# A change to a kernel

A Trainium2 kernel in Tile. Each change is traced through the code before it is run; then its result is given, and at the end why.

## The inputs

From the reference program:

~~~python
D_MODEL = 1024
BATCH = 1
SEQ = 256
DEPTH = 2
CTX_LEN = 256
GRID_W = 64
N_EVEN = (DEPTH + 1) // 2
N_ODD = DEPTH // 2
RMS_EPS = 1e-6
ADA_STD = 0.5 * D_MODEL ** -0.5
A_HEADS = 4
A_DK = 128
A_DV = 128
A_CHUNK = 64
A_WIDTH = A_HEADS * A_DV
B_GROUPS = 4
B_CH = 128
B_CHUNK = 128
B_WIDTH = B_GROUPS * B_CH
MIX_WIDTH = A_WIDTH + B_WIDTH
EVEN_IN = 3 * A_HEADS * A_DK + 2 * A_WIDTH + 2 * B_WIDTH
C_HEADS = 8
C_NOPE = 128
C_ROPE = 64
C_V = 128
C_QRANK = 384
C_KVRANK = 256
C_IN = C_QRANK + C_KVRANK + C_ROPE
Q_BLOCK = 128
ROPE_THETA = 10000.0
ATTN_SCALE = (C_NOPE + C_ROPE) ** -0.5
M_GROUPS = 4
M_PER_GROUP = 8
M_EXPERTS = M_GROUPS * M_PER_GROUP
M_TOPK = 2
M_FF = 512
M_ROWS = 256
kernel_name = 'hybrid_hgrn2_gmlp_mla_hmoe_dit'
_drawn_inputs = setup_inputs
def setup_inputs(seed: int = 0) -> dict:
    key = jax.random.key(seed)
    ks = iter(jax.random.split(key, 32))
    nrm = lambda shape, s: jax.random.normal(next(ks), shape, jnp.float32) * s
    gain = lambda shape: 1.0 + nrm(shape, 0.01)
    D = D_MODEL
    return {
        'x': nrm((BATCH, SEQ, D), 1.0),
        'c': nrm((BATCH, D), 1.0),
        'ctx': nrm((BATCH, CTX_LEN, D), 1.0),
        'c_ctx': nrm((D,), 1.0),
        'ada_w': nrm((DEPTH, D, 6 * D), ADA_STD),
        'ada_b': nrm((DEPTH, 6 * D), 0.01),
        'norm_mix_g': gain((DEPTH, D)),
        'norm_ffn_g': gain((DEPTH, D)),
        'ev_w_in': nrm((N_EVEN, D, EVEN_IN), D ** -0.5),
        'ev_lb_logits': nrm((N_EVEN + 1, A_HEADS * A_DK), 0.1),
        'ev_onorm_g': gain((N_EVEN, A_DV)),
        'ev_sgu_g': gain((N_EVEN, B_WIDTH)),
        'ev_w_s': nrm((N_EVEN, B_GROUPS, B_CHUNK, B_CHUNK), B_CHUNK ** -0.5),
        'ev_b_s': 1.0 + nrm((N_EVEN, B_GROUPS, B_CHUNK), 0.01),
        'ev_w_out': nrm((N_EVEN, MIX_WIDTH, D), MIX_WIDTH ** -0.5),
        'od_w_in': nrm((N_ODD, D, C_IN), D ** -0.5),
        'od_q_norm_g': gain((N_ODD, C_QRANK)),
        'od_w_uq': nrm((N_ODD, C_QRANK, C_HEADS * (C_NOPE + C_ROPE)), C_QRANK ** -0.5),
        'od_kv_norm_g': gain((N_ODD, C_KVRANK)),
        'od_w_ukv': nrm((N_ODD, C_KVRANK, C_HEADS * (C_NOPE + C_V)), C_KVRANK ** -0.5),
        'od_w_out': nrm((N_ODD, C_HEADS * C_V, D), (C_HEADS * C_V) ** -0.5),
        'moe_w_r1': nrm((DEPTH, D, M_GROUPS), D ** -0.5),
        'moe_b_r1': nrm((DEPTH, M_GROUPS), 0.01),
        'moe_w_r2': nrm((DEPTH, M_GROUPS, D, M_PER_GROUP), D ** -0.5),
        'moe_b_r2': nrm((DEPTH, M_GROUPS, M_PER_GROUP), 0.01),
        'moe_w_gu': nrm((DEPTH, M_EXPERTS, D, 2 * M_FF), D ** -0.5),
        'moe_w_dn': nrm((DEPTH, M_EXPERTS, M_FF, D), M_FF ** -0.5),
        'final_g': gain((D,)),
    }
def setup_inputs(seed=0):
    import zlib
    import numpy as np
    out = dict(_drawn_inputs(seed))
    spreads = {}
    factors = {'ctx': 2.858,
     'ada_b': 3.233,
     'norm_mix_g': 6.736,
     'norm_ffn_g': 5.628,
     'ev_lb_logits': 3.142,
     'ev_onorm_g': 8.0,
     'ev_sgu_g': 8.0,
     'ev_b_s': 8.0,
     'od_q_norm_g': 22.312,
     'od_kv_norm_g': 37.821,
     'moe_b_r1': 7.78,
     'moe_b_r2': 8.0,
     'final_g': 38.539}
    for name, (base, spread) in spreads.items():
        noise = np.random.default_rng([zlib.crc32(name.encode()), seed]).standard_normal(out[name].shape)
        drawn = base * np.exp(spread * noise) if base else spread * noise
        out[name] = __import__('jax').numpy.asarray(drawn.astype(out[name].dtype))
    for name, factor in factors.items():
        out[name] = (out[name] * factor).astype(out[name].dtype)
    return out
~~~

## The kernel

This version passes the check below. Parts that the changes do not touch are left out, as marked.

~~~python
from contextlib import ExitStack
import concourse.bass as bass
import concourse.tile as tile
from concourse import mybir
F32 = mybir.dt.float32
BF = mybir.dt.bfloat16
F32R = mybir.dt.float32r
I32 = mybir.dt.int32
AF = mybir.ActivationFunctionType
OP = mybir.AluOpType
AX = mybir.AxisListType
PSUM = bass.MemoryType.PSUM
DRAM = bass.MemoryType.DRAM
D = 1024
EPS = 1e-6
KC = 8
NE = 32
CAP = 64
MID = (4, 7)
GC = 2.0 * 0.7978845608028654 * 0.044715
def body(ctx, tc, I, out, dbg=None, stop=None):
    nc = tc.nc
    dbg = dbg or {}
    def open_wxa(l, n):
        wst = ExitStack()
        return wst, [wst.enter_context(tc.tile_pool(name=f"wxa{l}", bufs=n, side="right", reuse_waits="tile"))] * n
    consts = ctx.enter_context(tc.tile_pool(name="consts", bufs=1))
    wpa = ctx.enter_context(tc.tile_pool(name="wpa", bufs=2))
    wpb = ctx.enter_context(tc.tile_pool(name="wpb", bufs=2))
    dram = ctx.enter_context(tc.tile_pool(name="dram", bufs=1, space=DRAM))
    sm = ctx.enter_context(tc.tile_pool(name="sm", bufs=2))
    mm = nc.tensor.matmul
    tp = nc.tensor.transpose
    act = nc.scalar.activation
    V = nc.vector
# ... lines 36 to 39 left out
    xcp = ctx.enter_context(tc.tile_pool(name="xcp", bufs=1, reuse_waits="tile"))
    xx, xctx = consts.tile([128, 2, D], F32, name="xx"), xcp.tile([128, 2, D], F32, name="w")
    xs = [xx[:, 0], xx[:, 1], xctx[:, 0], xctx[:, 1]]
    for t in range(4):
        src = I["x"][0] if t < 2 else I["ctx"][0]
        nc.sync.dma_start(xs[t], src[(t % 2) * 128:(t % 2 + 1) * 128, :])
    iota = consts.tile([128, 128], F32, name="iota")
    nc.gpsimd.iota(iota, pattern=[[1, 128]], base=1, channel_multiplier=0, allow_small_or_imprecise_dtypes=True)
    ident = consts.tile([128, 128], F32, name="ident")
    nc.gpsimd.iota(ident, pattern=[[1, 128]], base=0, channel_multiplier=-1, allow_small_or_imprecise_dtypes=True)
    before = consts.tile([128, 128], BF, name="before")
    V.tensor_scalar(before, ident, 0.0, None, op0=OP.is_gt)
    V.tensor_scalar(ident, ident, 0.0, None, op0=OP.is_equal)
# ... lines 53 to 61 stand in the diff
        if bound:
            V.tensor_scalar(e, e, 1.0e19, None, op0=OP.min)
        act(e, e, AF.Ln, bias=1.0)
        act(e, e, AF.Exp, scale=-1.0)
    def rsqrt(ss, n, inv, base=None):
        v = sm.tile([128, 8], F32, name="rs_v", bufs=4)[:, :n]
        y = sm.tile([128, 8], F32, name="rs_y", bufs=6)[:, :n]
        a = sm.tile([128, 8], F32, name="rs_a", bufs=4)[:, :n]
        if base is None:
            V.tensor_scalar(v, ss, inv, EPS, op0=OP.mult, op1=OP.add)
        else:
            V.scalar_tensor_tensor(v, ss, inv, base, op0=OP.mult, op1=OP.add)
        act(y, v, AF.Ln)
        act(y, y, AF.Exp, scale=-0.5)
        V.tensor_tensor(a, y, y, op=OP.mult)
        V.tensor_tensor(a, a, v, op=OP.mult)
        V.tensor_scalar(a, a, -0.5, 1.5, op0=OP.mult, op1=OP.add)
        V.tensor_tensor(y, y, a, op=OP.mult)
# ... lines 80 to 82 left out
    def rstd_of(t, width, inv, junk=None):
        ss = sm.tile([128, 1], F32, name="ss", bufs=4)
        act(junk_of(width) if junk is None else junk, t, AF.Square, accum_out=ss)
# ... lines 86 to 88 left out
        (eng or V).tensor_tensor(L, src, H, op=OP.subtract)
    def mm3(out, lh, ll, rh, rl, start, stop):
        mm(out, lh, rh, start=start, stop=False, skip_group_check=True)
        mm(out, lh, rl, start=False, stop=False, skip_group_check=True)
        return mm(out, ll, rh, start=False, stop=stop, skip_group_check=True)
# ... lines 94 to 97 left out
    def spread(dst, rows, Q, tag):
        for c in range(2):
            p = Q(tag, (128, 4, 128))
            for j in range(4):
                mm(p[:, j, :], ident[0:8, 4 * c + j, None].to_broadcast([8, 128]), rows, start=True, stop=True)
            act(dst[:, 512 * c:512 * c + 512], p.rearrange("p j n -> p (j n)"), AF.Copy)
    class Router:
        def __init__(self, l, NT, rs, cp, Q, eng=nc.gpsimd):
            self.l, self.NT, self.Q = l, NT, Q
            self.hs = [None] * NT
            self.mod = None
            wr = self.wr = cp.tile([128, KC, 40], F32, name="wr")
            br = self.br = cp.tile([128, 40], F32, name="br")
            nc.gpsimd.memset(wr[:, :, 4:8], 0.0)
            nc.gpsimd.memset(br[:, 4:8], -1.0e38)
            eng.dma_start(wr[:, :, 0:4], I["moe_w_r1"][l].rearrange("(p k) g -> p k g", k=KC))
            for g in range(4):
                eng.dma_start(wr[:, :, 8 * g + 8:8 * g + 16], I["moe_w_r2"][l, g].rearrange("(p k) e -> p k e", k=KC))
            b1, b2 = I["moe_b_r1"][l], I["moe_b_r2"][l]
            eng.dma_start(br[:, 0:4], bass.AP(tensor=b1.tensor, offset=b1.offset, ap=[[0, 128], [1, 4]]))
            eng.dma_start(br[:, 8:40], bass.AP(tensor=b2.tensor, offset=b2.offset, ap=[[0, 128], [1, 32]]))
            fill = lambda t, pattern, base, cm: nc.gpsimd.iota(t, pattern=pattern, base=base, channel_multiplier=cm,
                                                               allow_small_or_imprecise_dtypes=True)
            self.io8 = cp.tile([128, 8], F32, name="io8")
            fill(self.io8, [[1, 8]], 0, 0)
            self.thr = rs.tile([128, 8], F32, name="thr")
            fill(self.thr, [[128, 8]], CAP, 0)
            self.cm = rs.tile([128, NT, 32], F32, name="cm")
            self.wsel = rs.tile([128, NT, 32], F32, name="wsel")
            self.nb = rs.tile([128, 32], F32, name="nb")
            self.nx = rs.tile([128, 1], I32, name="nx")
            self.Mb = rs.tile([128, NT, 32], BF, name="Mb")
            self.lg = cp.tile([128, NT, 40], F32, name="lg")
            self.v0 = cp.tile([128, NT], F32, name="v0")
# ... lines 132 to 155 left out
        def tile(self, t):
            cp, Q, c = self.cp, self.Q, t // 2
            ss = sm.tile([128, 1], F32, name="ss", bufs=4)
            act(junk_of(512), xs[t][:, 512:1024], AF.Square, accum_out=ss)
            rstd = rsqrt(ss, 1, 1.0 / D, self.v0[:, t:t + 1])
            xT = self.hp.tile([128, KC, 128], F32, name=self.hn, bufs=2)
            xv = xs[t].rearrange("t (p k) -> t k p", k=KC)
            for kk in range(2):
                p = Q("bt", (128, 4, 128))
                for k in range(4):
                    tp(p[:, k, :], xv[:, kk * 4 + k, :], ident)
                act(xT[:, kk * 4:kk * 4 + 4, :], p, AF.Copy)
            pl = Q("bt")
            for k in range(KC):
                mm(pl[:, 0:40], xT[:, k, :], self.wA[c][:, k, :], start=k == 0, stop=k == KC - 1)
            V.scalar_tensor_tensor(self.lg[:, t, :], pl[:, 0:40], rstd, self.bS[c], op0=OP.mult, op1=OP.add)
            return rstd
        def rows(self, t, rstd, hs, A=None, S=None):
# ... lines 174 to 189 left out
        def route(self, t0, t1):
            NT, cp, Q, lg, l = t1 - t0, self.cp, self.Q, self.lg[:, t0:t1], self.l
            ts = slice(t0, t1)
            def small(shape, name, dt=F32):
                return cp.tile([128, NT] + shape, dt, name=f"{name}{t0}")
# ... lines 195 to 225 left out
            cm = self.cm[:, ts]
            V.scalar_tensor_tensor(cm, prk[:, 0:NT, :], 1.0, Mb[:, ts], op0=OP.add, op1=OP.mult)
            ge = small([4], "gex")
            V.tensor_tensor(ge, lg[:, :, 0:4], m1[:, :, 0:1].to_broadcast([128, NT, 4]), op=OP.subtract)
            act(ge, ge, AF.Exp)
# ... lines 231 to 237 left out
            act(w2, w2, AF.Exp)
            V.tensor_scalar(w1, w2, 1.0, None, op0=OP.add)
            V.reciprocal(w1, w1)
            V.tensor_tensor(w1, w1, gs.to_broadcast([128, NT, 5]), op=OP.mult)
            V.tensor_tensor(w2, w1, w2, op=OP.mult)
            for h, w in ((hb, w1), (h2, w2)):
                src = h1 if h is hb else h2
                V.tensor_tensor(h.rearrange("p t g e -> p (t g) e"), src.rearrange("p t g e -> p (t g) e"),
                                w.rearrange("p t g -> p (t g)")[:, :, None].to_broadcast([128, NT * 5, 8]), op=OP.mult)
            V.tensor_tensor(fl(hw), fl(hb), fl(h2), op=OP.add)
            chosen(self.wsel[:, ts], hw)
        def blocks(self, cp, Q):
# ... lines 250 to 256 stand in the diff
            nxf = cp.tile([128, 1], F32, name="nxf")
            V.tensor_reduce(nxf, self.nb, axis=AX.X, op=OP.add)
            V.tensor_copy(self.nx, nxf)
    mark = {}
    def load(src, pool, eng=nc.sync):
        r = []
        for i in range(src.shape[0] // 512):
            w = pool.tile([128, 4, src.shape[1]], F32, name="w")
            mark["load"] = eng.dma_start(w, src[i * 512:(i + 1) * 512, :].rearrange("(k p) n -> p k n", p=128))
            r.append(w)
        return r
    mod = dram.tile([2, 6, 2, D], F32, name="mod")
    def even_layer(HL, main):
        pst = ExitStack()
        P = Ps(pst, "ps0", 4, 3, 1)
        W_in, W_out = I["ev_w_in"][0], I["ev_w_out"][0]
        rs = main.enter_context(tc.tile_pool(name="rs0", bufs=1, reuse_waits="tile"))
        ast = ExitStack()
        ap = ast.enter_context(tc.tile_pool(name="ada", bufs=1))
        with ExitStack() as st:
            ep = st.enter_context(tc.tile_pool(name="early", bufs=1))
            mp = st.enter_context(tc.tile_pool(name="mix0", bufs=1))
# ... lines 279 to 409 left out
            def proj(aH, aL, nxt, pre=None):
                w = ahead.pop(0)
                acc = [P("mm") for _ in range(4)]
                for k in range(KC):
                    if pre is not None:
                        pre(k)
                    WH = mp.tile([128, 512], F32R, name="WH", bufs=4)
                    WL = mp.tile([128, 512], F32R, name="WL", bufs=4)
# ... lines 418 to 428 left out
            gp = gst.enter_context(tc.tile_pool(name="gla", bufs=1, side="right", reuse_waits="tile"))
            lb = gp.tile([128, 512], F32, name="lb")
            olb = gp.tile([128, 512], F32, name="olb")
            with tc.issue_after(mark["load"].ins):
# ... lines 433 to 440 left out
                R = Router(0, 4, rs, ap, P, nc.sync)
# ... lines 442 to 471 left out
            def head_proj(h, nxt):
                w = ahead.pop(0)
                acc = [P("mm") for _ in range(4)]
                for k in range(KC):
                    WH = mp.tile([128, 512], F32R, name="WH", bufs=4)
                    WL = mp.tile([128, 512], F32R, name="WL", bufs=4)
# ... lines 478 to 495 left out
            def gla(h):
                qT, f, v = H.pop(h)
                hs = slice(h * 128, (h + 1) * 128)
# ... lines 499 to 507 left out
                qd, kd, kt, S, dec = {}, {}, {}, {}, {}
                for d in range(2):
# ... lines 510 to 525 left out
                    px = P("bt", (128, 4, 128))
# ... lines 527 to 545 left out
                for d in range(2):
                    S[d] = gp.tile([128, 7, 128], F32, name=f"S{d}")
# ... lines 548 to 574 left out
                pt = P("bt")
# ... lines 576 to 605 left out
            wst, wxa = open_wxa(0, 5)
            vp = st.enter_context(tc.tile_pool(name="gate0", bufs=1, reuse_waits="tile"))
# ... lines 608 to 633 left out
            for t in range(4):
                gu = vp.tile([128, 512], F32, name="gv", bufs=2)
                gelu(gu, zu[:, t, :])
                V.tensor_tensor(gu, gu, sv[:, t, :], op=OP.mult)
                pt = P("bt", (128, 4, 128))
# ... lines 639 to 643 left out
            for k in range(KC):
                cat_split(k)
                WH = mp.tile([128, 512], F32R, name="WH", bufs=4)
                WL = mp.tile([128, 512], F32R, name="WL", bufs=4)
# ... lines 648 to 652 left out
        with ExitStack() as st:
            cp = st.enter_context(tc.tile_pool(name="out0", bufs=1, reuse_waits="tile"))
            R.cp = R.hp = cp
            R.hn = "h2T"
            def residual(t, half, p):
                hs = slice(half * 512, (half + 1) * 512)
                if t % 2 == 0:
                    g_ = mod[0, 2, t // 2]
                    gates[half] = cp.tile([128, 512], F32, name="gate", bufs=2)
# ... lines 662 to 672 left out
            for t in range(4):
                c = t // 2
                if t % 2 == 0:
                    rows[c] = (bcast_row(cp, mod[0, 4, c], D, "rA"), bcast_row(cp, mod[0, 3, c], D, "rS"))
                acc = P("mm")
                for k in range(KC):
                    if t == 0:
                        WH.append(cp.tile([128, 512], F32R, name=f"WH{k}"))
                        WL.append(cp.tile([128, 512], F32R, name=f"WL{k}"))
                        split(w[k // 4][:, k % 4, :], WH[k], WL[k])
                    mm3(acc, tok(cH, k, t), tok(cL, k, t), WH[k], WL[k], k == 0, k == KC - 1)
                R.half(t)
                residual(t, 1, acc)
                rstd = R.tile(t)
                if t == 3:
                    R.route(0, 3)
                    R.route(3, 4)
                R.rows(t, rstd, HL.tile([128, 2, D], F32R, name=("hH0", "hL0", "hH1", "hL1")[t]), *rows[c])
            while adaq:
                ada_next()
        ast.close()
        pst.close()
        return wst, wxa, R
    def moe(R, wxa, nwb, out=None):
# ... lines 697 to 703 stand in the diff
                nc.gpsimd.dma_start(fgr, I["final_g"].rearrange("(k p) -> k p", p=128))
            wxb = st.enter_context(tc.tile_pool(name=f"wxb{l}", bufs=nwb, reuse_waits="tile"))
            n_load = 6 * NE
            if l == 0:
                turn = [wpb] * 2 + [wpa] * 2 + wxa + [wxb] * nwb
                turn = [turn[(i - n_load) % len(turn)] for i in range(len(turn))]
            else:
                turn = [wpb] * 2 + [wpa] * 2 + wxa + [xcp] + [wxb] * nwb
            loads = []
            def load_to(n):
                for i in range(len(loads), min(n, n_load)):
                    p, j = divmod(i, 12)
                    e, j, src = (2 * p + j // 4, j % 4, I["moe_w_gu"]) if j < 8 else (2 * p + (j - 8) // 2, j % 2, I["moe_w_dn"])
                    w = turn[i % len(turn)].tile([128, 2, D], F32, name="w")
                    if i >= n_load - 4:
                        c = (i - n_load + 4) // 2
                        v = w.rearrange("p k (h n) -> p (k h) n", h=2)
                        for e in range(2):
                            nc.sync.dma_start(v[:, 2 * e:2 * e + 2],
                                              src[l, NE - 2 + e, j * 256:(j + 1) * 256, c * 512:(c + 1) * 512]
                                              .rearrange("(k p) n -> p k n", p=128))
                        loads.append(v)
# ... lines 726 to 797 stand in the diff
                    cs_ = slice(c * 512, (c + 1) * 512)
                    for t in range(2):
                        mm(z[t][c], ident, xs[t][:, cs_], start=True, stop=False, skip_group_check=c == 0)
                    for k in range(4):
                        for par in range(2):
                            mm(py[c][64 * par:64 * par + 64, :], hT[par][:, k // 2, k % 2, :],
                               w[2 * c + k // 2][:, 2 * par + k % 2, :], start=k == 0, stop=k == 3)
                    y.append(yy[:, c])
                    V.scalar_tensor_tensor(y[c], py[c], ws, gate[0][:, cs_], op0=OP.mult, op1=OP.mult)
                    if c == 0:
                        y0 = mo.tile([128, 2, 512], F32R, name="y0")
                        split(y[0], y0[:, 0], y0[:, 1])
                for c in range(2):
                    cs_ = slice(c * 512, (c + 1) * 512)
                    for t in range(2):
                        if c:
                            mm(z[t][c], PT[:, t, :].bitcast(F32), y[c], start=False, stop=True)
                        else:
                            for part in range(2):
                                mm(z[t][c], PT[:, t, :], y0[:, part], start=False, stop=part == 1, skip_group_check=True)
                    for t in range(2):
                        ss = sm.tile([128, 1], F32, name="ss", bufs=4)
                        act(junk_of(512), z[t][c], AF.Square, accum_out=ss)
                        V.tensor_tensor(o[t][:, cs_], z[t][c], fg[:, cs_], op=OP.mult)
                        if c == 0:
                            V.tensor_scalar(v0[:, t:t + 1], ss, 1.0 / D, EPS, op0=OP.mult, op1=OP.add)
                            continue
                        rstd = rsqrt(ss, 1, 1.0 / D, v0[:, t:t + 1])
# ... lines 826 to 834 stand in the diff
                            mm(py[c][64 * par:64 * par + 64, :], hT[par][:, k // 2, k % 2, :],
                               w[2 * c + k // 2][:, 2 * par + k % 2, :], start=k == 0, stop=k == 3)
                    for i in range(2):
                        y = ys[:, i]
# ... lines 839 to 845 stand in the diff
                        y0 = mo.tile([128, 2, 512], F32R, name=f"y{i}")
                        split(y, y0[:, 0], y0[:, 1])
                        for t in (2 * i, 2 * i + 1):
                            cb = Q("ad")
# ... lines 850 to 857 stand in the diff
                        for c in range(2):
                            for par in range(2):
                                mm(py[c][64 * par:64 * par + 64, :], hT[par][:, k // 2, k % 2, :],
                                   w_[par][:, k % 2, c * 512:(c + 1) * 512], start=k == 0, stop=k == 3)
                y = [mo.tile([128, 2, 512], F32R, name=f"y{c}") for c in range(2)]
# ... lines 863 to 876 stand in the diff
                inc = small([32], "oinc0")
                V.tensor_copy(inc, nb)
                for i, sh in enumerate((1, 2, 4, 8, 16)):
                    nxt = small([32], f"oinc{(i + 1) % 2}")
                    V.tensor_copy(nxt[:, 0:sh], inc[:, 0:sh])
                    V.tensor_tensor(nxt[:, sh:32], inc[:, sh:32], inc[:, 0:32 - sh], op=OP.add)
                    inc = nxt
                sta = small([32], "osta")
                V.tensor_tensor(sta, inc, nb, op=OP.subtract)
                blk = small([1], "oblk")
                V.memset(blk, 0.0)
                with tc.For_i(0, n, 1):
                    oh, oh2 = small([32], "ooh"), small([32], "ooh2")
                    V.tensor_scalar(oh, sta, blk, None, op0=OP.is_le)
                    V.tensor_scalar(oh2, inc, blk, None, op0=OP.is_gt)
                    V.tensor_tensor(oh, oh, oh2, op=OP.mult)
                    ef, r0 = small([1], "oef"), small([1], "or0")
                    V.tensor_tensor(oh2, oh, iota[:, 0:32], op=OP.mult)
                    V.tensor_reduce(ef, oh2, axis=AX.X, op=OP.add)
                    V.tensor_scalar(ef, ef, -1.0, None, op0=OP.add)
                    ei = small([1], "oei", I32)
                    V.tensor_copy(ei, ef)
                    V.tensor_tensor(oh2, oh, sta, op=OP.mult)
                    V.tensor_reduce(r0, oh2, axis=AX.X, op=OP.add)
                    V.tensor_tensor(r0, blk, r0, op=OP.subtract)
                    V.tensor_scalar(r0, r0, 128.0, float(CAP), op0=OP.mult, op1=OP.add)
                    V.tensor_scalar(blk, blk, 1.0, None, op0=OP.add)
                    tmp = small([NT, 32], "otmp")
                    cme, we = small([NT, 1], "ocme"), small([NT, 1], "owe")
                    for src, dst in ((cm, cme), (wsel, we)):
                        V.tensor_tensor(tmp, src, oh[:, None, :].to_broadcast([128, NT, 32]), op=OP.mult)
                        V.tensor_reduce(dst[:, :, 0], tmp, axis=AX.X, op=OP.add)
                    V.tensor_scalar(cme[:, :, 0], cme[:, :, 0], r0, None, op0=OP.subtract)
                    eb = nc.values_load(ei[0:1, 0:1], engines=[mybir.EngineType.SP], min_val=0, max_val=NE - 1)
                    def chunk(src, j):
                        w = wpa.tile([128, 2, D], F32, name="w")
# ... lines 913 to 951 stand in the diff
            lp = st.enter_context(tc.tile_pool(name="mla", bufs=1, reuse_waits="tile"))
            Q = Ps(st, "psa", 4, 4)
            R = Router(1, 2, rs, lp, Q)
            W_in = I["od_w_in"][0]
            wa, wb = load(W_in[:, 0:384], wpa), load(W_in[:, 384:704], wpb)
            cs = lp.tile([128, 2, 2, 128], F32, name="cs")
            nc.gpsimd.dma_start(cs, I["rope"].rearrange("(t p) a n -> p t a n", p=128))
            rows = lp.tile([53, 128], F32, name="mrow")
            nc.gpsimd.dma_start(rows[48:51, :], I["od_q_norm_g"][0].rearrange("(k p) -> k p", p=128))
            nc.gpsimd.dma_start(rows[51:53, :], I["od_kv_norm_g"][0].rearrange("(k p) -> k p", p=128))
            nc.gpsimd.dma_start(rows[0:32, :], mod[1, 0:2].rearrange("g c (k p) -> (g c k) p", p=128))
            for g in range(2):
                nc.gpsimd.dma_start(rows[32 + 8 * g:40 + 8 * g, :], mod[1, 3 + g, 0].rearrange("(k p) -> k p", p=128))
            pm = Q("bt")
            tp(pm[:, 0:53], rows, ident[0:53, 0:53])
# ... lines 967 to 970 left out
            R.mod = rs.tile([128, 2, KC], F32, name="rmod")
            V.tensor_copy(R.mod.rearrange("p g k -> p (g k)"), pm[:, 32:48])
# ... lines 973 to 986 left out
            with tc.tile_pool(name="inp", bufs=2, reuse_waits="tile") as ip:
                def normT(p, width, t, dst, g0, low=None):
# ... lines 989 to 992 left out
                    pt = Q("bt", (128, 4, 128))
# ... lines 994 to 1004 left out
                def modulated(t):
# ... lines 1006 to 1008 left out
                    hT = ip.tile([128, KC, 128], F32, name="hT")
                    for kk in range(2):
# ... lines 1011 to 1013 left out
                        for j in range(4):
                            k = kk * 4 + j
                            if j % 2:
                                act(hT[:, k, :], p[:, j, :], AF.Identity, scale=cols[:, 1, c, k:k + 1],
                                    bias=cols[:, 0, c, k:k + 1])
# ... lines 1019 to 1023 left out
                for t in range(4):
                    hT = hT_
# ... lines 1026 to 1043 left out
                    pt = Q("bt")
# ... lines 1045 to 1049 left out
            kp = st.enter_context(tc.tile_pool(name="kn", bufs=2, reuse_waits="tile"))
            with tc.tile_pool(name="att", bufs=1, reuse_waits="tile") as at:
# ... lines 1052 to 1062 left out
                for g in range(4):
# ... lines 1064 to 1067 left out
                    pt = Q("bt", (128, 2, 256))
# ... lines 1069 to 1091 left out
                    for h in range(2):
# ... lines 1093 to 1106 left out
                        for t in range(2):
# ... lines 1108 to 1115 left out
                            P = at.tile([128, 4, 128], F32, name="P", bufs=2)
# ... lines 1117 to 1121 left out
                            pt = Q("bt", (128, 4, 128))
# ... lines 1123 to 1130 left out
            with tc.tile_pool(name="rt1", bufs=1, reuse_waits="tile") as R.cp, \
                    tc.tile_pool(name="out1", bufs=1, reuse_waits="tile") as cp:
                R.hp, R.hn = kp, "kn"
                gate = bcast_row(cp, mod[1, 2, 0], D, "gate", eng=nc.gpsimd)
                R.fold(cp)
                ws = [load(I["od_w_out"][0][:, half * 512:(half + 1) * 512], (wpa, wpb)[half]) for half in range(2)]
                def residual(t, half, p):
                    hs = slice(half * 512, (half + 1) * 512)
# ... lines 1139 to 1142 left out
                for k in range(KC):
                    kn = kp.tile([128, 2, 512], F32R, name="kn")
                    WH, WL = kn[:, 0], kn[:, 1]
# ... lines 1146 to 1153 left out
                for t in range(2):
                    tq = slice(t * 128, (t + 1) * 128)
                    acc = Q("mm")
                    for k in range(KC):
                        if t == 0:
                            WH.append(cp.tile([128, 512], F32R, name=f"WH{k}"))
                            WL.append(cp.tile([128, 512], F32R, name=f"WL{k}"))
                            split(ws[1][k // 4][:, k % 4, :], WH[k], WL[k], nc.gpsimd if k % 2 else None)
                        mm3(acc, oH[:, k, tq], oL[:, k, tq], WH[k], WL[k], k == 0, k == KC - 1)
                    residual(t, 1, acc)
                    rstds.append(R.tile(t))
                R.route(0, 2)
                for t in range(2):
                    R.rows(t, rstds[t], HL.tile([128, 2, D], F32R, name=f"s{t}"))
        return R
    with ExitStack() as main:
        HL = main.enter_context(tc.tile_pool(name="hl", bufs=1))
        wst, wxa, R = even_layer(HL, main)
        if stop != "even":
            moe(R, wxa, 4)
        wst.close()
    if stop:
        return
    wst, wxa = open_wxa(1, 8)
# ... lines 1178 to 1184 stand in the diff
        'od_kv_norm_g', 'od_w_ukv', 'od_w_out', 'moe_w_r1', 'moe_b_r1', 'moe_w_r2', 'moe_b_r2', 'moe_w_gu',
        'moe_w_dn', 'final_g']
def rope_table():
    import numpy as np
    half, grid_w, seq = 32, 64, 256
    inv = np.float32(10000.0) ** (-np.arange(0, half, 2, dtype=np.float32) / np.float32(half))
    r = np.repeat(np.arange(seq // grid_w, dtype=np.float32), grid_w)
# ... lines 1192 to 1196 left out
def kernel(**inputs):
# ... lines 1198 to 1201 left out
    arrays, I = {}, {}
    for name in _INS + ["rope"]:
        a = rope_table() if name == "rope" else np.ascontiguousarray(inputs[name])
        arrays[f"in_{name}_dram"] = a
        I[name] = nc.dram_tensor(f"in_{name}_dram", a.shape, mybir.dt.from_np(a.dtype), kind="ExternalInput").ap()
# ... lines 1207 to 1212 left out
~~~

## The check

Each version is built for the chip and then run in the instruction-level simulator with its race detector on. The run must end, and the outputs must be finite and agree with the reference within bounds. A version can fail by a data race, a semaphore race, a deadlock, NaN or inf, wrong values, a read of memory that it has not written, or a refusal by the build. The simulator fills memory that was never written with NaN and refuses most reads of bytes that still belong to an earlier tile. Tile gives a tile its slot at its first write; tiles of one tag take their slots in the order in which the code first writes them, while other ready work may be reordered; a deadlock over slots is found when the kernel is built. The race detector takes semaphore waits and drains, with what follows from them, as order. Queue order serves between TensorE's matmuls and transposes, except in the row-tile case below; on another engine it does not order a compute instruction's write after an earlier compute instruction's read, whatever the distance. It also counts as data races, when nothing orders them, two engines on one PSUM bank and 32-partition quadrant, reads included; two matmuls from different row tiles of one tiling mode into one bank and quadrant; and two Pool instructions in which different Q7 cores both read or both write the same 16 partitions, the cores being counted from each operand's start partition. A wait on an engine's compute instruction covers its earlier compute instructions. Most reads of SBUF or PSUM bytes last written under another tensor's name are refused, padding included.

## Change 1, to the kernel above

~~~diff
--- before.py
+++ after.py
@@ -53,9 +53,9 @@
     ones = consts.tile([128, 128], BF, name="ones")
     V.memset(ones, 1.0)
     class Ps:
-        def __init__(self, st, name, nacc, nbt, nad=0):
+        def __init__(self, st, name, nacc, nbt, nad=0, ngu=0, ndn=0):
             self.pool = st.enter_context(tc.tile_pool(name=name, bufs=1, space=PSUM, reuse_waits="tile"))
-            self.n = {"mm": nacc, "bt": nbt, "ad": nad}
+            self.n = {"mm": nacc, "bt": nbt, "ad": nad, "gu": ngu, "dn": ndn}
         def __call__(self, tag, shape=(128, 512)):
             return self.pool.tile(list(shape), F32, name=tag, bufs=self.n[tag])
     def sigmoid_of(e, bound=True):
@@ -250,7 +250,7 @@
             pc = Q("bt")
             for u in range(self.NT):
                 mm(pc[:, 0:32], ones, self.Mb[:, u, :], start=u == 0, stop=u == self.NT - 1)
-            nbm = cp.tile([128, 256], F32, name="hh", bufs=1).rearrange("p (e i) -> p e i", i=8)
+            nbm = cp.tile([128, 256], F32, name="hh", bufs=2).rearrange("p (e i) -> p e i", i=8)
             V.tensor_copy(nbm, pc[:, 0:32, None].to_broadcast([128, 32, 8]))
             V.tensor_tensor(nbm, nbm, self.thr[:, None, :].to_broadcast([128, 32, 8]), op=OP.is_gt)
             V.tensor_reduce(self.nb, nbm, axis=AX.X, op=OP.add)
@@ -697,7 +697,7 @@
         l, NT, cm, wsel, nb, nx, hs = R.l, R.NT, R.cm, R.wsel, R.nb, R.nx, R.hs
         with ExitStack() as st:
             mo = st.enter_context(tc.tile_pool(name=f"moe{l}", bufs=1, reuse_waits="tile"))
-            Q = Ps(st, f"psm{l}", 4, 2, 2)
+            Q = Ps(st, f"psm{l}", 0, 1, 3, 2, 2)
             gate = [bcast_row(mo, mod[l, 5, c], D, f"gt{c}", eng=nc.gpsimd) for c in range(NT // 2)]
             if out is not None:
                 fgr = mo.tile([8, 128], F32, name="fgr")
@@ -726,72 +726,98 @@
                         continue
                     nc.sync.dma_start(w, src[l, e, j * 256:(j + 1) * 256, :].rearrange("(k p) n -> p k n", p=128))
                     loads.append(w)
-            def gather(places, weights, io):
-                a = places.shape[2]
-                P = mo.tile([128, NT, 128], F32R, name="P", bufs=1)
+            def onehots(places, io, name="P"):
+                a, n = places.shape[2], io.shape[1]
+                P = mo.tile([128, NT, a * n], F32, name=name, bufs=1)
+                V.tensor_tensor(P.rearrange("p t (a n) -> p t a n", a=a),
+                                io[:, None, None, :].to_broadcast([128, NT, a, n]),
+                                places[:, :, :, None].to_broadcast([128, NT, a, n]), op=OP.is_equal)
+                return P
+            def weigh(P, weights):
+                a = weights.shape[2]
+                n = P.shape[2] // a
                 Pv = P.rearrange("p t (a n) -> p t a n", a=a)
-                V.tensor_tensor(Pv, io[:, None, None, :].to_broadcast([128, NT, a, 128 // a]),
-                                places[:, :, :, None].to_broadcast([128, NT, a, 128 // a]), op=OP.is_equal)
-                G = [Q("mm") for _ in range(2)]
-                n = NT * 2
-                for i in range(n):
-                    t, part = divmod(i, 2)
-                    for c in range(2):
-                        mm(G[c], P[:, t, :], hs[t][:, part, 512 * c:512 * c + 512], start=i == 0, stop=i == n - 1)
-                Pw = mo.tile([128, NT, 128], F32, name="Pw")
-                V.tensor_tensor(Pw.rearrange("p t (a n) -> p t a n", a=a), Pv.bitcast(F32),
-                                weights[:, :, :, None].to_broadcast([128, NT, a, 128 // a]), op=OP.mult)
-                Gs = mo.tile([128, 8, 128], F32, name="Gs")
-                for c in range(2):
-                    act(Gs[:, 4 * c:4 * c + 4].rearrange("p j n -> p (j n)"), G[c], AF.Copy)
-                xT = mo.tile([128, 8, 128], F32, name="xT", bufs=2)
-                for c in range(2):
-                    px = Q("bt", (128, 4, 128))
-                    for j in range(4):
-                        tp(px[:, j, :], Gs[:, 4 * c + j, :], ident)
-                    xc_ = xT[:, 4 * c:4 * c + 4, :]
+                V.tensor_tensor(Pv, Pv, weights[:, :, :, None].to_broadcast([128, NT, a, n]), op=OP.mult)
+            def gather(P, xT):
+                n = P.shape[2]
+                m = 512 // n
+                Pr = P.bitcast(F32R)
+                for cb in range(8 // m):
+                    px = Q("ad", (128, m, n))
+                    for j in range(m):
+                        k = cb * m + j
+                        for i in range(2 * NT):
+                            t, part = divmod(i, 2)
+                            mm(px[:, j, :], hs[t][:, part, 128 * k:128 * k + 128], Pr[:, t, :],
+                               start=i == 0, stop=i == 2 * NT - 1)
                     if R.mod is None:
-                        V.tensor_copy(xc_, px)
-                    else:
-                        S, A = [R.mod[:, g, 4 * c:4 * c + 4, None].to_broadcast([128, 4, 128]) for g in range(2)]
-                        V.tensor_tensor(xc_, px, A, op=OP.mult)
-                        V.tensor_tensor(xc_, xc_, S, op=OP.add)
+                        if cb % 2:
+                            act(xT[:, cb * m:cb * m + m], px, AF.Copy)
+                        else:
+                            V.tensor_copy(xT[:, cb * m:cb * m + m], px)
+                        continue
+                    for j in range(m):
+                        k = cb * m + j
+                        S, A = [R.mod[:, g, k:k + 1] for g in range(2)]
+                        if j % 2:
+                            act(xT[:, k], px[:, j], AF.Identity, scale=A, bias=S)
+                        else:
+                            V.tensor_scalar(xT[:, k], px[:, j], A, S, op0=OP.mult, op1=OP.add)
+            def back(Pw, b):
                 pt = Q("bt", (128, 4, 128))
                 for t in range(NT):
-                    tp(pt[:, t, :], Pw[:, t, :], ident)
-                ws = mo.tile([128, 1], F32, name="ws", bufs=2)
+                    tp(pt[:, t, :], Pw[:, t, 128 * b:128 * b + 128], ident)
+                ws = mo.tile([128, 1], F32, name="ws", bufs=4)
                 act(junk_of(NT * 128), pt[:, 0:NT, :].rearrange("p t n -> p (t n)"), AF.Copy, accum_out=ws)
-                PT = mo.tile([128, NT, 128], F32R, name="PT", bufs=2)
+                PT = mo.tile([128, NT, 128], F32R, name="PT", bufs=3)
                 V.tensor_scalar(PT, pt[:, 0:NT, :], 0.0, None, op0=OP.is_gt)
-                return xT, PT, ws
-            def gate_up(xT, pars, wg):
-                gus = [Q("mm") for _ in pars]
+                return PT, ws
+            def gate_up(xT, base, wg):
+                gu = Q("gu")
                 for j in range(4):
                     w_ = wg(j)
-                    for par, gu in zip(pars, gus):
+                    for k in (2 * j, 2 * j + 1):
+                        w = w_[:, k % 2, :].rearrange("p (a c n) -> p c a n", a=2, c=2)
+                        for c in range(2):
+                            mm(gu[64 * c:64 * c + 64, :], xT[:, k, base:base + CAP], w[:, c],
+                               start=k == 0, stop=k == KC - 1)
+                return hidden(gu)
+            def hidden(gu):
+                e = mo.tile([128, 256], F32, name="he", bufs=2)
+                h = mo.tile([128, 256], F32, name="hh", bufs=2)
+                act(e, gu[:, 0:256], AF.Exp, scale=-1.0)
+                V.tensor_copy(h, gu[:, 0:256])
+                sigmoid_of(e)
+                V.tensor_tensor(h, h, gu[:, 256:512], op=OP.mult)
+                V.tensor_tensor(h, h, e, op=OP.mult)
+                return h
+            def turned(h):
+                ph = Q("bt", (128, 2, 2, 2, CAP))
+                for par in range(2):
+                    for j in range(2):
+                        tp(ph[:, par, j].rearrange("p c s -> p (c s)"), h[par][:, j * 128:(j + 1) * 128], ident)
+                r = []
+                for par in range(2):
+                    hT = mo.tile([128, 2, 2, CAP], F32, name="hT", bufs=2)
+                    act(hT.rearrange("p c j s -> p j c s"), ph[:, par], AF.Copy)
+                    r.append(hT)
+                return r
+            def gate_up_both(xT, wg):
+                gus = [Q("gu") for _ in range(2)]
+                for j in range(4):
+                    w_ = wg(j)
+                    for par in range(2):
                         for k in (2 * j, 2 * j + 1):
                             w = w_[:, k % 2, :].rearrange("p (a c n) -> p c a n", a=2, c=2)
                             for c in range(2):
-                                mm(gu[64 * c:64 * c + 64, :], xT[:, k, 64 * par:64 * par + 64], w[:, c],
+                                mm(gus[par][64 * c:64 * c + 64, :], xT[:, k, CAP * par:CAP * par + CAP], w[:, c],
                                    start=k == 0, stop=k == KC - 1)
-                r = []
-                for gu in gus:
-                    h = mo.tile([128, 256], F32, name="hh", bufs=1)
-                    act(h, gu[:, 0:256], AF.Exp, scale=-1.0)
-                    sigmoid_of(h)
-                    V.tensor_tensor(h, h, gu[:, 0:256], op=OP.mult)
-                    V.tensor_tensor(h, h, gu[:, 256:512], op=OP.mult)
-                    ph = Q("bt")
-                    for j in range(2):
-                        tp(ph[:, j * 128:(j + 1) * 128], h[:, j * 128:(j + 1) * 128], ident)
-                    hT = mo.tile([128, 2, 2, CAP], F32, name="hT", bufs=2)
-                    act(hT.rearrange("p c j s -> p j c s"), ph[:, 0:256].rearrange("p (j c s) -> p j c s", j=2, c=2), AF.Copy)
-                    r.append(hT)
-                return r
+                return [hidden(gu) for gu in gus]
             def finish(hT, w, PT, ws, fg):
-                py = [Q("ad") for _ in range(2)]
-                z = [[Q("mm") for _ in range(2)] for _ in range(2)]
-                o = [mo.tile([128, D], F32, name="xT", bufs=2) for _ in range(2)]
+                py = [Q("dn") for _ in range(2)]
+                z = [[Q(n) for n in ("gu", "ad")] for _ in range(2)]
+                o_ = mo.tile([128, 2, D], F32, name="xT", bufs=1)
+                o = [o_[:, t] for t in range(2)]
                 v0 = mo.tile([128, 2], F32, name="v0")
                 y, yy = [], mo.tile([128, 2, 512], F32, name="y1")
                 for c in range(2):
@@ -826,9 +852,10 @@
                         V.tensor_scalar(o[t], o[t], rstd, None, op0=OP.mult)
                         (nc.sync, nc.scalar)[t].dma_start(out[0, t * 128:(t + 1) * 128, :], o[t])
             def settle(hT, w, PT, ws):
-                py = [Q("bt") for _ in range(2)]
+                py = [Q("dn") for _ in range(2)]
+                ysx = mo.tile([128, 2, 2, 512], F32, name="xT", bufs=1)
                 for c in range(2):
-                    ys = mo.tile([128, 2, 512], F32, name="Gs" if c else "xT", bufs=1 if c else 2)
+                    ys = ysx[:, c]
                     cs_ = slice(c * 512, (c + 1) * 512)
                     for k in range(4):
                         for par in range(2):
@@ -839,7 +866,7 @@
                         V.scalar_tensor_tensor(y, py[c], ws, gate[i][:, cs_], op0=OP.mult, op1=OP.mult)
                         if c:
                             for t in (2 * i, 2 * i + 1):
-                                z = Q("mm")
+                                z = Q("gu")
                                 mm(z, PT[:, t, :].bitcast(F32), y, start=True, stop=True)
                                 V.tensor_tensor(xs[t][:, cs_], xs[t][:, cs_], z, op=OP.add)
                             continue
@@ -850,8 +877,8 @@
                             for part in range(2):
                                 mm(cb, PT[:, t, :], y0[:, part], start=part == 0, stop=part == 1)
                             V.tensor_tensor(xs[t][:, cs_], xs[t][:, cs_], cb, op=OP.add)
-            def down(hT, wd, PT, ws):
-                py = [Q("mm") for _ in range(2)]
+            def down(hT, wd, ws):
+                py = [Q("dn") for _ in range(2)]
                 for j in range(2):
                     w_ = wd(j)
                     for k in (2 * j, 2 * j + 1):
@@ -863,14 +890,17 @@
                 for c in range(2):
                     act(y[c][:, 0], py[c], AF.Identity, scale=ws)
                     V.scalar_tensor_tensor(y[c][:, 1], py[c], ws, y[c][:, 0], op0=OP.mult, op1=OP.subtract)
-                for t in range(NT):
-                    for c in range(2):
-                        cb = Q("ad")
-                        for part in range(2):
-                            mm(cb, PT[:, t, :], y[c][:, part], start=part == 0, stop=part == 1)
-                        hs_ = slice(c * 512, (c + 1) * 512)
-                        V.tensor_tensor(cb, cb, gate[t // 2][:, hs_], op=OP.mult)
-                        V.tensor_tensor(xs[t][:, hs_], xs[t][:, hs_], cb, op=OP.add)
+                return y
+            def combine(y, PT, n0, n1):
+                for n in range(n0, n1):
+                    c, t = divmod(n, NT)
+                    cb = Q("ad")
+                    for part in range(2):
+                        mm(cb, PT[:, t, :], y[c][:, part], start=part == 0, stop=part == 1)
+                    hs_ = slice(c * 512, (c + 1) * 512)
+                    z = mo.tile([128, 512], F32, name="z", bufs=2)
+                    V.tensor_tensor(z, cb, gate[t // 2][:, hs_], op=OP.mult)
+                    nc.gpsimd.tensor_tensor(xs[t][:, hs_], xs[t][:, hs_], z, op=OP.add)
             def overflow(n):
                 def small(shape, name, dt=F32):
                     return mo.tile([128] + shape, dt, name=name)
@@ -913,39 +943,75 @@
                         nc.sync.dma_start(w, src[l][bass.ds(eb, 1), j * 256:(j + 1) * 256, :]
                                           .rearrange("e (k p) n -> p (e k) n", p=128))
                         return w
-                    xT, PT, ws = gather(cme, we, iota)
-                    hT = gate_up(xT, (0, 1), lambda j: chunk(I["moe_w_gu"], j))
-                    down(hT, lambda j: [chunk(I["moe_w_dn"], j)] * 2, PT, ws)
-            def pair(p):
-                return gather(cm[:, :, 2 * p:2 * p + 2], wsel[:, :, 2 * p:2 * p + 2], iota[:, 0:CAP])
-            cur = pair(0)
-            R.blocks(mo, Q)
-            for p in range(NE // 2):
+                    P = onehots(cme, iota)
+                    xT = mo.tile([128, 8, 256], F32, name="xT", bufs=1)
+                    gather(P, xT[:, :, 0:128])
+                    weigh(P, we)
+                    PT, ws = back(P, 0)
+                    h = gate_up_both(xT, lambda j: chunk(I["moe_w_gu"], j))
+                    hT = turned(h)
+                    y = down(hT, lambda j: [chunk(I["moe_w_dn"], j)] * 2, ws)
+                    combine(y, PT, 0, 2 * NT)
+            pes = {mybir.EngineType.PE}
+            NP, last = NE // 2, NE // 2 - 1
+            h, y = None, None
+            prev = None
+            backs = {}
+            def one_hots(g):
+                return onehots(cm[:, :, 4 * g:4 * g + 4], iota[:, 0:CAP])
+            def gathered(P):
+                xT = mo.tile([128, 8, 256], F32, name="xT", bufs=1)
+                gather(P, xT)
+                return xT
+            def step(p):
+                nonlocal xT, P, prev
                 load_to(12 * p + 12)
                 w = loads[12 * p:12 * p + 12]
-                last = p == NE // 2 - 1
-                if last and out is not None:
-                    fg = mo.tile([128, D], F32, name="Gs")
-                    spread(fg, fgr, Q, "bt")
-                xT, PT, ws = cur
-                hT = gate_up(xT, (0,), lambda j: w[j])
-                if p + 1 < NE // 2:
-                    cur = pair(p + 1)
-                hT += gate_up(xT, (1,), lambda j: w[4 + j])
-                if last and out is None:
+                odd = p % 2
+                b = 128 * odd
+                h = [gate_up(xT, b + CAP * par, lambda j: w[4 * par + j]) for par in range(2)]
+                if odd and p < last:
+                    P = one_hots((p + 1) // 2)
+                n = 2 * NT
+                if prev is not None:
+                    combine(*prev, 0, n - 2)
+                hT = turned(h)
+                if prev is not None:
+                    combine(*prev, n - 2, n)
+                if odd and p < last:
+                    xT = gathered(P)
+                    weigh(P, wsel[:, :, 2 * p + 2:2 * p + 6])
+                    backs[p + 1] = back(P, 0)
+                elif not odd:
+                    backs[p + 1] = back(P, 1)
+                PT, ws = backs.pop(p)
+                if p < last:
+                    prev = (down(hT, lambda j: (w[8 + j], w[10 + j]), ws), PT)
+                elif out is None:
                     settle(hT, w[8:], PT, ws)
-                elif last:
+                else:
                     finish(hT, w[8:], PT, ws, fg)
-                else:
-                    down(hT, lambda j: (w[8 + j], w[10 + j]), PT, ws)
-                if p == MID[l]:
-                    i = len(loads)
-                    while turn[i % len(turn)] is not wpa:
-                        i += 1
-                    load_to(i)
-                    n = nc.values_load(nx[0:1, 0:1], min_val=0, max_val=15)
-                    with tc.If(n > 0):
-                        overflow(n)
+            P = one_hots(0)
+            with tc.manual_schedule(engines=pes):
+                xT = gathered(P)
+                weigh(P, wsel[:, :, 0:4])
+                backs[0] = back(P, 0)
+                R.blocks(mo, Q)
+                for p in range(MID[l] + 1):
+                    step(p)
+            i = len(loads)
+            while turn[i % len(turn)] is not wpa:
+                i += 1
+            load_to(i)
+            n = nc.values_load(nx[0:1, 0:1], min_val=0, max_val=15)
+            with tc.If(n > 0):
+                overflow(n)
+            with tc.manual_schedule(engines=pes):
+                for p in range(MID[l] + 1, NP):
+                    if p == last and out is not None:
+                        fg = mo.tile([128, D], F32, name="P")
+                        spread(fg, fgr, Q, "bt")
+                    step(p)
     def odd_layer(HL, main):
         rs = main.enter_context(tc.tile_pool(name="rs1", bufs=1, reuse_waits="tile"))
         with ExitStack() as st:
@@ -1178,7 +1244,7 @@
     with ExitStack() as main:
         HL = main.enter_context(tc.tile_pool(name="hl1", bufs=1, side="right", reuse_waits="tile"))
         R = odd_layer(HL, main)
-        moe(R, wxa, 5, out)
+        moe(R, wxa, 4, out)
     wst.close()
 _INS = ['x', 'c', 'ctx', 'c_ctx', 'ada_w', 'ada_b', 'norm_mix_g', 'norm_ffn_g', 'ev_w_in', 'ev_lb_logits',
         'ev_onorm_g', 'ev_sgu_g', 'ev_w_s', 'ev_b_s', 'ev_w_out', 'od_w_in', 'od_q_norm_g', 'od_w_uq',
~~~

### Trace

1. The diff, in order.
   - `Ps`: adds tags `gu` and `dn`.
   - `blocks`: tag `hh` goes from `bufs=1` to 2, shape [128,256].
   - `moe`: `Ps(st, ..., 0, 1, 3, 2, 2)`.
   - `onehots`, `weigh`, `gather`, `back` replace the old `gather`. P is an F32 [128,NT,a*n] tile, tag `P`, `bufs=1`. xT becomes [128,8,256] at the caller, tag `xT`, `bufs=1` (was [128,8,128], `bufs=2`). PT has 3 slots, ws 4, and Gs and Pw are gone.
   - `gate_up`, `hidden`, `turned`, `gate_up_both`: banks `gu`, `bt`; tiles `he`, `hh`, `hT`, two slots each.
   - `finish`, `settle`: `dn`, `gu`, `ad`; output staging in tag `xT`.
   - `down` returns y; `combine` is split off, with tile `z` and a Pool add into xs.
   - `overflow` calls the new helpers.
   - The pair loop becomes `step(p)` with `prev`, `backs`, `xT`, `P` carried between steps, and PE order manual.
   - Layer 1 `nwb` goes from 5 to 4.

2. PSUM count. `mm` 0, `bt` 1, `ad` 3, `gu` 2, `dn` 2 makes 8 banks, the whole PSUM. Does anything in `moe` still ask for `mm`? The printed users include `blocks` (`bt`), `spread(fg, fgr, Q, "bt")`, `finish` (`dn`, `gu`, `ad`, `bt`-free) and `settle` (`dn`, `gu`, `ad`). No printed line requests a zero-slot tag. A pair gather has n = 256, m = 2, so a [128,2,256] F32 tile is 2048 bytes, one bank. An overflow gather has n = 128, m = 4, also 2048 bytes.

3. Accumulation inside one bank. In `gather`, each j runs a complete start..stop group before the next j begins in the same `px`. The Trainium skill's PSUM page says that `first_mm` clears bits over the whole bank, not data; group j=0 is already finished when j=1 starts, so its sums stay. In `gate_up`, c=0 and c=1 write partitions 0-63 and 64-127, which are different quadrants, so their interleaved groups do not clear each other.

4. Operand legality of the new lines. `nc.gpsimd.tensor_tensor(xs.., xs.., z)` reads SBUF only: z is copied out of `cb` by Vector. `V.tensor_tensor(h, h, gu[:, 256:512])` has one PSUM input. `tensor_scalar` with A and S takes two F32 [128,1] pointers of the same dtype. `P.bitcast(F32R)` reads a tile written as F32; its values are 0 and 1, exact either way, and no printed line settles whether the builder minds the view.

5. Does `weigh` destroy the one-hot before the gather has read it? In `step`, `xT = gathered(P)` precedes `weigh(P, ...)` in code, both on the same tile, so Tile tracks the write after the read. Then `back(P, 0)` and, a step later, `back(P, 1)` read weighted P. PT is `pt > 0`, which suits positive softmax weights. Values hold.

6. Steady-state slots. Step 0: `gate_up` twice on xT base 0 and 64, `turned`, `backs[1] = back(P, 1)`, `down` into `y0`, `y1`; `prev` holds them. Step 1: base 128 and 192, `P = one_hots(1)` after the last reader of old P, `combine(*prev, 0, n-2)`, `turned`, the rest of `combine`, then `gathered`, and `down`. Is the single xT slot free when `gathered` writes it? Both `gate_up` calls of step 1 precede it in PE order. Are y0, y1 free when `down` writes again? All 2*NT combines of `prev` precede it. So ordinary steps close with one slot each.

7. Last step. Step 15 has `p < last` false, so no new P or xT is made; `fg` takes tag `P` at 4096 bytes, while layer 1's P is 2*256*4 = 2048 bytes and its last reader was `back(P, 1)` in step 14. `o_` takes `xT` after the step 15 gate_ups. `h[par]` needs two `hh` slots and has two.

8. The middle trip: the overflow block. `MID = (4, 7)` is unchanged. For layer 0, `for p in range(MID[l] + 1)` runs steps 0 to 4. Which carried tiles are live on leaving it? xT was last gathered in step 3, for pairs 4 and 5; step 4 read columns 0-127, and columns 128-255 are read only by step 5 (`b = 128 * odd`). `prev` is step 4's (y, PT), and its readers are step 5's `combine` calls. `backs[5]` holds PT and ws.

9. What does `overflow` then ask for? `P = onehots(cme, iota)`: slot 1 of 1; the old P had its last read at step 4's `back(P, 1)`, so it is free in layer 0. `PT`: prev's, backs[5]'s and this one make three, equal to `bufs=3`. `xT = mo.tile([128, 8, 256], F32, name="xT", bufs=1)`: same pool `mo`, same tag, one slot, and the slot belongs to the step 3 tile until step 5's matmuls have read it. `down` writes `y0`, `y1`, allocated without `bufs` in a `bufs=1` pool, while `prev` still holds them.

10. Could step 5's `gate_up` be moved ahead of the If and free xT? Its first write is to a `gu` tile, and `overflow` writes `gu` earlier in code through `gate_up_both`. Tiles of one tag are first written in code order, so step 5's `gu` comes after overflow's. Overflow's `gu` matmuls need overflow's xT, which needs the slot. The cycle is: overflow xT → release of the old xT → step 5 `gate_up` → its `gu` tile → overflow's `gu` → overflow xT. The second cycle is alike: overflow's y → release of prev's y → step 5 `combine` → its `ad` tile, behind overflow's `ad`.

11. Does a runtime count of n = 0 escape it? The slots are assigned at build, and the body of `tc.If(n > 0)` is scheduled whatever n is. The replaced code had `xT` in two slots and had finished each pair's combine inside `down` before the If, so only the `cur` pieces crossed it; those two protections left together.

12. Layer 1. MID is 7, an odd step: it gathers pairs 8 and 9 before the If, so xT is live, and P as well, because `back(P, 1)` for pair 9 runs in step 8. Overflow's `onehots` wants the single `P` slot, so layer 1 meets the same obstruction one tile earlier.

13. Weighing. Bank sums, accumulation groups and steady-state reuse close. The crossing of the If does not: single-slot `xT`, `y0` and `y1` are held by readers placed after a block that must itself first-write those tags. This holds on every schedule that keeps tag order and should be found while the kernel is built, before any value or race can appear. The F32R view of P is the lesser doubt. The forecast is a slot deadlock.

Verdict before the run: it deadlocks (chance of passing: 6 in 100).

### Result

The version deadlocked.

~~~text
DeadlockException: Deadlock detected!
Tile w_9593 (needed by I-9594, InstDMACopy from kernel.py::727) is waiting for a slot of tag 'w' (without tag= or offset=, a tile's tag is its name) of pool 'xcp' (bufs=1); all of that tag's slots are held by w_74.
Tile w_5686 (needed by I-5687, InstDMACopy from kernel.py::727) is waiting for a slot of tag 'w' (without tag= or offset=, a tile's tag is its name) of pool 'wpb' (bufs=2); all of that tag's slots are held by w_5129, w_5131.
Tile xT_5218 (needed by I-5147, BassTileConditionalBlock from kernel.py::1007) is waiting for a slot of tag 'xT' (without tag= or offset=, a tile's tag is its name) of pool 'moe0' (bufs=1); all of that tag's slots are held by xT_4849.
Tile w_5682 (needed by I-5683, InstDMACopy from kernel.py::727) is waiting for a slot of tag 'w' (without tag= or offset=, a tile's tag is its name) of pool 'wxb0' (bufs=4); all of that tag's slots are held by w_5125, w_5127, w_5459, w_5680.
Tile w_5694 (needed by I-5695, InstDMACopy from kernel.py::727) is waiting for a slot of tag 'w' (without tag= or offset=, a tile's tag is its name) of pool 'wxa0' (bufs=5); all of that tag's slots are held by w_5449, w_5451, w_5453, w_5455, w_5457.
If the tiles on a line above must be live at the same time, raise bufs= for their tag or give some of them another tag.
  line 1274, in kernel: with tile.TileContext(nc, schedule_with_timeline_sim=True) as tc:
~~~

## Trying a fix

Step 9 found it, and step 12 its layer 1 form. The message's xT_5218, needed by conditional block I-5147, is overflow's tile; xT_4849, holding the only slot of 'moe0', is the tile kept for step 5. The four 'w' lines are likely loads stalled behind it.

~~~diff
--- before.py
+++ after.py
@@ -17,5 +17,5 @@
 NE = 32
 CAP = 64
-MID = (4, 7)
+MID = (5, 7)
 GC = 2.0 * 0.7978845608028654 * 0.044715
 def body(ctx, tc, I, out, dbg=None, stop=None):
@@ -969,7 +969,8 @@
                 w = loads[12 * p:12 * p + 12]
                 odd = p % 2
+                ahead = odd and p < last and p != MID[l]
                 b = 128 * odd
                 h = [gate_up(xT, b + CAP * par, lambda j: w[4 * par + j]) for par in range(2)]
-                if odd and p < last:
+                if ahead:
                     P = one_hots((p + 1) // 2)
                 n = 2 * NT
@@ -979,5 +980,5 @@
                 if prev is not None:
                     combine(*prev, n - 2, n)
-                if odd and p < last:
+                if ahead:
                     xT = gathered(P)
                     weigh(P, wsel[:, :, 2 * p + 2:2 * p + 6])
@@ -1000,4 +1001,6 @@
                 for p in range(MID[l] + 1):
                     step(p)
+                combine(*prev, 0, 2 * NT)
+                prev = None
             i = len(loads)
             while turn[i % len(turn)] is not wpa:
@@ -1008,5 +1011,10 @@
                 overflow(n)
             with tc.manual_schedule(engines=pes):
-                for p in range(MID[l] + 1, NP):
+                m = MID[l] + 1
+                P = one_hots(m // 2)
+                xT = gathered(P)
+                weigh(P, wsel[:, :, 2 * m:2 * m + 4])
+                backs[m] = back(P, 0)
+                for p in range(m, NP):
                     if p == last and out is not None:
                         fg = mo.tile([128, D], F32, name="P")
~~~

Both layers now stop after an odd step with prev combined and the next gather not begun, so no P, xT, PT, ws, y0 or y1 has a reader beyond the If. Layer 0 preloads weights 72 to 76, none in wpa, whose tiles 64 and 65 belong to pair 5. No tile is added. The F32R view of an F32 tile and a race of the new Pool add remain untested behind the deadlock. Chance of passing: 66 in 100.

The patched version was refused by the build.

~~~text
DOES NOT COMPILE: [INTERNAL_ERROR] [NCC_INLA001] Unhandled exception with message: === BIR verification failed ===
Reason: Instruction output is consumed by FP32r matmult I-4091 but is not rounded to FP32r
Instruction: I-4086
Opcode: TensorTensor
Instruction Source: (TensorTensor: I-4086)Source Kernel "kernel:"File "kernel.py",line 732
Output index: 0
Argument AP:
Access Pattern: [[1024,128],[1,1024]]
Offset: 0
Memory Location: {P_4085}@SB<0,111680>(128x4096)#Internal DebugInfo: <P_4085||[128, 4, 256]>
[cut]
~~~

### A second try, on top of the first

The first try cured its fault: the slot deadlock is gone, and the build now shows one that it hid, the F32R doubt of steps 4 and 13. I-4086 at line 732 is likely the is_equal TensorTensor of onehots: it writes P_4085, shape [128, 4, 256], declared F32. gather reads it as P.bitcast(F32R) in FP32r matmult I-4091, and the verifier wants an output rounded to FP32r; exact values do not excuse it. The rest is cut. The change made the tile F32 so that weigh could multiply in place. The repair needs F32R one-hots for gather and unrounded F32 weights for back. Declaring P alone F32R would round the weights, and an F32 view in place would mix writers under one name. A fresh F32 tile of tag P, rebuilt by weigh after gather, needs no second slot.

~~~diff
--- before.py
+++ after.py
@@ -727,20 +727,20 @@
                     nc.sync.dma_start(w, src[l, e, j * 256:(j + 1) * 256, :].rearrange("(k p) n -> p k n", p=128))
                     loads.append(w)
-            def onehots(places, io, name="P"):
+            def onehots(places, io, dt=F32R):
                 a, n = places.shape[2], io.shape[1]
-                P = mo.tile([128, NT, a * n], F32, name=name, bufs=1)
+                P = mo.tile([128, NT, a * n], dt, name="P", bufs=1)
                 V.tensor_tensor(P.rearrange("p t (a n) -> p t a n", a=a),
                                 io[:, None, None, :].to_broadcast([128, NT, a, n]),
                                 places[:, :, :, None].to_broadcast([128, NT, a, n]), op=OP.is_equal)
                 return P
-            def weigh(P, weights):
-                a = weights.shape[2]
-                n = P.shape[2] // a
+            def weigh(places, weights, io):
+                P = onehots(places, io, F32)
+                a, n = weights.shape[2], io.shape[1]
                 Pv = P.rearrange("p t (a n) -> p t a n", a=a)
                 V.tensor_tensor(Pv, Pv, weights[:, :, :, None].to_broadcast([128, NT, a, n]), op=OP.mult)
+                return P
             def gather(P, xT):
                 n = P.shape[2]
                 m = 512 // n
-                Pr = P.bitcast(F32R)
                 for cb in range(8 // m):
                     px = Q("ad", (128, m, n))
@@ -749,5 +749,5 @@
                         for i in range(2 * NT):
                             t, part = divmod(i, 2)
-                            mm(px[:, j, :], hs[t][:, part, 128 * k:128 * k + 128], Pr[:, t, :],
+                            mm(px[:, j, :], hs[t][:, part, 128 * k:128 * k + 128], P[:, t, :],
                                start=i == 0, stop=i == 2 * NT - 1)
                     if R.mod is None:
@@ -947,5 +947,5 @@
                     xT = mo.tile([128, 8, 256], F32, name="xT", bufs=1)
                     gather(P, xT[:, :, 0:128])
-                    weigh(P, we)
+                    P = weigh(cme, we, iota)
                     PT, ws = back(P, 0)
                     h = gate_up_both(xT, lambda j: chunk(I["moe_w_gu"], j))
@@ -982,5 +982,5 @@
                 if ahead:
                     xT = gathered(P)
-                    weigh(P, wsel[:, :, 2 * p + 2:2 * p + 6])
+                    P = weigh(cm[:, :, 2 * p + 2:2 * p + 6], wsel[:, :, 2 * p + 2:2 * p + 6], iota[:, 0:CAP])
                     backs[p + 1] = back(P, 0)
                 elif not odd:
@@ -996,5 +996,5 @@
             with tc.manual_schedule(engines=pes):
                 xT = gathered(P)
-                weigh(P, wsel[:, :, 0:4])
+                P = weigh(cm[:, :, 0:4], wsel[:, :, 0:4], iota[:, 0:CAP])
                 backs[0] = back(P, 0)
                 R.blocks(mo, Q)
@@ -1014,5 +1014,5 @@
                 P = one_hots(m // 2)
                 xT = gathered(P)
-                weigh(P, wsel[:, :, 2 * m:2 * m + 4])
+                P = weigh(cm[:, :, 2 * m:2 * m + 4], wsel[:, :, 2 * m:2 * m + 4], iota[:, 0:CAP])
                 backs[m] = back(P, 0)
                 for p in range(m, NP):
~~~

The FP32r matmults now read a tile declared and written F32R, and back reads a separate F32 tile with unrounded weights. Tag P keeps one slot: the F32R tile's last reader, gather, precedes weigh's first write, and back(P, 1) precedes the next one_hots, so no space is added and no cycle forms. The values stay the same. The race detector and the comparison are still to come; the Pool add into xs is the main remaining doubt. Chance of passing: 80 in 100.

The patched version passed the check.

The run confirms that the pair of patches builds and passes races and values; the patched version was not run on a chip. It cures both faults and silences nothing. Given up: the overlap of the gather for pairs 6 and 7 (layer 0) or 8 and 9 (layer 1), and of the combine of pair 5 or 7, with the steps around the If. Also, `weigh` repeats the comparison. `MID` 5, the early combine and the delayed gather were not tested alone. No other place needs mending.

## Why change 1 failed

Tile holds a slot until its tile's last access has finished, and schedules a `tc.If` body as one unit. A tile first written in that body therefore needs a slot that is not held by a tile whose reader must come after the block. A reader that stands later in the code does no harm if it can be ordered ahead of the block; here the order of the `gu` and `ad` tiles forbids that. Before the change, two `xT` slots and a combine inside `down` protected these lines.

The second fault has its own rule: the build's verifier wants a TensorTensor that writes an operand of an FP32r matmult to write it rounded to FP32r. A bitcast at the reader does not supply that. The replaced `gather` declared its one-hot tile F32R and kept the weights in a separate F32 tile.

On a chip. The build stops while the instructions are being ordered, so no program exists and nothing reaches a chip.

The trace in hindsight. Steps 8 to 10 decided it: xT live from step 3, one slot, readers behind the block. Step 11 errs in "only the `cur` pieces crossed it": with 60 loads after step 4 and a 13-long `turn`, `load_to(i)` reaches 64, so four weight tiles crossed as well. The first message confirms the wait on the xT slot; it does not name the `gu` edge of step 10, the y0/y1 cycle of steps 9 and 10 or the layer 1 P cycle of step 12. The patched version closes none of these cycles, since `prev` is combined before the block and the next gather comes after it. Step 4's doubt over the F32R view, which step 13 called the lesser one, was a second fault: exact values 0 and 1 did not satisfy the build.

To carry over. When software pipelining carries tiles across a conditional block, list the tiles still to be read after it and compare each tag's slot count with what the block's own body allocates, even if the block rarely runs. When a tile feeds an FP32r matmult, also check that its writer writes F32R, since a view at the reader is not enough.
